# A change to a kernel

A Trainium2 kernel in raw Bass. Each change is traced through the code before it is run; then its result is given, and at the end why.

## The inputs

From the reference program:

~~~python
D_MODEL = 1024
BATCH = 1
SEQ = 256
DEPTH = 2
N_A = DEPTH // 2
N_B = DEPTH - N_A
GLA_HEADS = 4
GLA_DK = (D_MODEL // 2) // GLA_HEADS
GLA_DV = D_MODEL // GLA_HEADS
GLA_GATE_RANK = 16
GLA_TAU = 16.0
GLA_CHUNK = 64
GLA_COLS = (GLA_HEADS * GLA_DK, GLA_HEADS * GLA_DK, GLA_HEADS * GLA_DV, GLA_HEADS * GLA_DV, GLA_GATE_RANK)
GLA_SPLITS = list(np.cumsum(GLA_COLS)[:-1].tolist())
GLA_IN = int(sum(GLA_COLS))
DIFF_HEADS = 8
DIFF_DH = 64
DIFF_VD = 2 * DIFF_DH
Q_BLOCK = 128
MLP_HIDDEN = 4 * D_MODEL
NORM_EPS = 1e-6
DEPTH_2 = 1
MEM_LEN = 256
EPS = 1e-6
NEG_INF = -1e30
CONV_DIM = D_MODEL
CONV_KERNEL = 31
SSD_INNER = 2 * D_MODEL
SSD_HEAD_DIM = 64
SSD_HEADS = SSD_INNER // SSD_HEAD_DIM
SSD_GROUPS = 4
SSD_STATE = 128
SSD_CONV = 4
SSD_CHUNK = 128
SSD_XBC = SSD_INNER + 2 * SSD_GROUPS * SSD_STATE
ATTN_HEADS = 16
ATTN_KV_HEADS = 4
ATTN_HEAD_DIM = 64
ATTN_DIM = ATTN_HEADS * ATTN_HEAD_DIM
ATTN_KV_DIM = ATTN_KV_HEADS * ATTN_HEAD_DIM
ATTN_WINDOW = 128
def setup_inputs(seed=0):
    out = dict(first_inputs(seed))
    for name, value in second_inputs(seed + 1).items():
        if name != "x":
            out[name + "_2"] = value
    return out
def setup_inputs(seed=0):
    import zlib
    import numpy as np
    out = dict(_drawn_inputs(seed))
    spreads = {}
    factors = {'a_head_norm': 4.422,
     'kv_norm': 6.182,
     'k_norm': 8.0,
     'b_norm': 8.0,
     'b_q_norm': 8.0,
     'b_lambda': 8.0,
     'b_head_norm': 7.392,
     'rel_table_2': 8.0,
     'norm_mix_2': 8.0,
     'gate_bias_2': 8.0,
     'conv_dw_b_2': 8.0,
     'conv_ln_g_2': 8.0,
     'conv_ln_b_2': 25.029,
     'ssd_conv_b_2': 8.0,
     'ssd_D_2': 64.0,
     'ssd_norm_g_2': 8.0,
     'attn_q_norm_2': 8.0,
     'attn_k_norm_2': 8.0,
     'attn_sinks_2': 33.061,
     'norm_xattn_2': 8.0,
     'norm_mem_2': 8.0,
     'xattn_q_norm_2': 8.0,
     'xattn_k_norm_2': 8.0,
     'norm_mlp_2': 6.603}
    for name, (base, spread) in spreads.items():
        noise = np.random.default_rng([zlib.crc32(name.encode()), seed]).standard_normal(out[name].shape)
        drawn = base * np.exp(spread * noise) if base else spread * noise
        out[name] = __import__('jax').numpy.asarray(drawn.astype(out[name].dtype))
    for name, factor in factors.items():
        out[name] = (out[name] * factor).astype(out[name].dtype)
    return out
~~~

## The kernel

This version passes the check below. Parts that the changes do not touch are left out, as marked.

~~~python
from contextlib import ExitStack
import numpy as np
import concourse.bass as bass
from concourse import mybir
F32 = mybir.dt.float32
F32R = mybir.dt.float32r
BF16 = mybir.dt.bfloat16
ALU = mybir.AluOpType
ACT = mybir.ActivationFunctionType
AX = mybir.AxisListType
P = 128
D = 1024
T = 256
KC = D // P
NT = T // P
EPS = 1e-6
NEG = -1e30
GLA_HEADS, GLA_RANK, GLA_TAU = 4, 16, 16.0
DIFF_HEADS, DIFF_DH = 8, 64
# ... lines 20 to 25 stand in the diff
HID_GROUPS = 4
BAND = 3 * P
XZ = [("xbc", n // 5 * 3 + n % 5 // 2) if n % 5 % 2 == 0 else ("z", n // 5 * 2 + n % 5 // 2) for n in range(40)]
def taps_of(chunks):
    pairs = [chunks[i:i + 2] for i in range(0, len(chunks), 2)]
    return [(i, k) for pair in pairs for k in range(TAPS) for i in pair]
DVE_TAPS, POOL_TAPS = taps_of([6, 7]), taps_of([0, 1, 2, 3, 4, 5])
PAIR_ADDS = TAPS - 1
DOWN = [[(k, n) for k in (j // 2 * 2, j // 2 * 2 + 1) for n in range(j % 2 * 4, j % 2 * 4 + 4)] for j in range(4)]
DOWN += [[(k, n) for n in (2 * p, 2 * p + 1) for k in range(4, 8)] for p in range(4)]
DIFF_OUT = [[(k, n) for k in (j // 2 * 2, j // 2 * 2 + 1) for n in range(j % 2 * 4, j % 2 * 4 + 4)] for j in range(6)]
# ... lines 37 to 51 left out
HI_SLOTS = 4
BANKS = 4
# ... lines 54 to 65 left out
PARAMS = [
# ... lines 67 to 70 left out
    ("xq_norm", 2), ("xk_norm", 2), ("norm_mlp2", 8), ("dt_bias", SSD_HEADS), ("A_log", SSD_HEADS),
    ("sinks", SWA_HEADS), ("b_lambda", 4 * DIFF_DH), ("w_z", KC * GLA_RANK), ("w_dt", KC * SSD_HEADS),
# ... lines 73 to 78 left out
CONSTS = [("ident", P), ("bones", P), ("upto", P), ("after", P), ("oh", BAND)]
CCOL, NCON = {}, 0
for _name, _width in CONSTS:
    CCOL[_name] = NCON
# ... lines 83 to 86 left out
def program(nc, w_d, par_d, con_d, gm_d, x_d, mem_d, band_d, out_d):
    ctx = ExitStack()
    with ctx:
        def sb(name, shape, dt=F32):
            return ctx.enter_context(nc.sbuf_tensor(name, shape, dt))
        def sem(name):
            return ctx.enter_context(nc.semaphore(name))
        raw = sb("raw", [P, RING, 2, D])
        w_hi = sb("w_hi", [P, HI_SLOTS, KC, P], F32R)
        w_lo = sb("w_lo", [P, HI_SLOTS, KC, P], BF16)
        H = sb("H", [P, KC, T])
        par = sb("par", [P, NPAR])
        con = sb("con", [P, NCON])
        ones = sb("ones", [P, P])
        ident_b = sb("ident_b", [P, P], BF16)
        later_b = sb("later_b", [P, P], BF16)
        eps = sb("eps", [P, 1])
        one = sb("one", [P, 1])
        sumsq = sb("sumsq", [P, T])
        sqtmp = sb("sqtmp", [P, T])
        lnt = sb("lnt", [P, 2, T])
        lnt_tok = sb("lnt_tok", [P, NT])
        rstd = sb("rstd", [P, T])
        rstd_mem = sb("rstd_mem", [P, T])
        rtok = sb("rtok", [P, NT])
        rtok_mem = sb("rtok_mem", [P, NT])
        hn_sqb = sb("hn_sqb", [P, 2, T])
        hn_rb = sb("hn_rb", [P, 2, T])
        gains = sb("gains", [P, 16])
        ARENA = 20480
        arena = sb("arena", [P, ARENA])
        ps = ctx.enter_context(nc.psum_tensor("ps", [P, 8, 512], F32))
        class XSet:
            def __init__(self, name):
                self.both = sb(name + "_both", [P, KC, 2, T], F32R)
                self.hi, self.lo = self.both[:, :, 0], self.both[:, :, 1]
                self.bf = sb(name + "_bf", [P, KC, T], BF16)
# ... lines 124 to 127 left out
        def ccol(name, rows=P, n=P):
            return con[0:rows, CCOL[name]:CCOL[name] + n]
        ident, bones, upto_m, after_m = ccol("ident"), ccol("bones"), ccol("upto"), ccol("after")
        class Cut:
            def __init__(self, at=0):
                self.at = at
            def __call__(self, *shape, rows=P):
                n = int(np.prod(shape))
                a = arena[0:rows, self.at:self.at + n]
# ... lines 137 to 148 left out
        g_v = cut(NT, D)
        g_gate = cut(KC, T)
        g_la = cut(NT, 512)
        g_lt = cut(NT, 512)
        decayed_at = cut.at
        g_ke = cut(2, (LEVELS + 1) * P)
        g_qe = cut(2, (LEVELS + 1) * P)
        g_kx, g_qx = cut(GLA_HEADS, P), cut(GLA_HEADS, P)
        g_sm = cut((LEVELS + 1) * P)
        g_att = cut(GLA_HEADS, 3, P)
        g_z = cut(T, rows=GLA_RANK + 1 + 15)
        small_hi, small_lo = sb("small_hi", [P, KC * SSD_HEADS], F32R), sb("small_lo", [P, KC * SSD_HEADS], BF16)
# ... lines 161 to 166 stand in the diff
        g_ro = cut(2, T)
        cut = Cut()
        m_relu, m_sq = cut(2, T), cut(2, T)
        cut = Cut(1024)
        d_k, d_q = cut(DIFF_HEADS, T), cut(DIFF_HEADS, T)
        d_v = cut(NT, D)
        d_p = cut(2, 2, T)
        d_a0 = cut(2, T)
        d_a = cut(2, T)
        d_at = cut(2, T)
# ... lines 177 to 182 left out
        w_row = cut(BAND, rows=SWA_HEADS)
        cut = Cut(0)
        s_small = cut(12, NT * SSD_HEADS)
# ... lines 186 to 198 left out
        s_xd = cut(2, NT, 512)
# ... lines 200 to 209 left out
        w_v = cut(NT, 256)
# ... lines 211 to 219 left out
        x_v = cut(NT, D)
# ... lines 221 to 235 left out
        set_done, bf_set, pad_set = sem("set_done"), sem("bf_set"), sem("pad_set")
        sq_step = sem("sq_step")
        stat_mm, ln_done, rstd_done = sem("stat_mm"), sem("ln_done"), sem("rstd_done")
        sq_done = sem("sq_done")
        hn_sq, hn_mm, hn_ln, hn_r, hn_out = [sem("hn_" + n) for n in ("sq", "mm", "ln", "r", "out")]
        out_done = sem("out_done")
        band_set, band_mm, band_out, band_in = sem("band_set"), sem("band_mm"), sem("band_out"), [sem("band_in0"), sem("band_in1")]
        dve_step = sem("dve_step")
        act_step = sem("act_step")
        ga = {n: sem("g_" + n) for n in ("z", "zs", "logit", "abs", "sp", "la", "d", "e", "qk", "s", "m", "silu",
                                         "c", "x", "o", "sq", "og", "n", "r", "on")}
# ... lines 247 to 253 stand in the diff
        xa = {n: sem("x_" + n) for n in ("sq", "mm", "r", "out", "s", "max", "p", "n", "t", "pt", "o")}
        block = ctx.enter_context(nc.Block())
        def stat_rstd():
            return ps[:, 6, 0:T]
        def stat_tok():
            return ps[:, 6, T:T + NT]
        def down_sums(n):
            return ps[:, 4 + n // 2, n % 2 * T:(n % 2 + 1) * T]
        def down_pair(p):
            return ps[:, 4 + p, :].rearrange("p (n t) -> p n t", n=2)
# ... lines 264 to 267 left out
        def diff_sums(n):
            return gate_sums(n)
        def gla_out(h):
            return ps[:, (2, 2, 4, 6)[h], :]
        def gla_sums(h):
            return ps[:, (3, 3, 5, 7)[h], 0:T]
        def head_sums_at(k):
            return ps[:, 2 if DIFF_HEADS <= k < 2 * DIFF_HEADS or k >= HN_Q else 4 + k % 2, 0:T]
        def diff_scores_at():
            return ps[:, DIFF_BANK:DIFF_BANK + 2, :]
        def diff_norm_at(h):
# ... lines 279 to 284 stand in the diff
            return ps[:, 6, i % 2 * T:(i % 2 + 1) * T]
        def swa_scores_at():
            return ps[:, SWA_BANK:SWA_BANK + 2, :]
        @block.sync
        def _(sp):
            sp.dma_start(pcol("a_norm", 0, KC), par_d[:, 0:KC]).then_inc(norm_in, 16)
            for half in range(2):
                sp.dma_start(H[:, 4 * half:4 * half + 4], x_d[:, 4 * half:4 * half + 4]).then_inc(in_done[half], 16)
            for s in range(RING):
                sp.dma_start(raw[:, s].rearrange("p a b -> p (a b)"), w_d[s]).then_inc(slab_in[s], 16)
                if s == 0:
                    sp.dma_start(par[:, KC:], par_d[:, KC:]).then_inc(par_done, 16)
                if s == 1:
                    sp.dma_start(con[:], con_d).then_inc(con_done, 16)
# ... lines 299 to 311 left out
        def _(pe):
# ... lines 313 to 334 left out
            def opening_chunk(c, j, X, build, evicted):
                s, bank, late = j % HI_SLOTS, j % BANKS, (6, 7)
# ... lines 337 to 352 left out
                products(late)
                rests(late).then_inc(gemm_done, 1)
            def token_half(c, X, build, banks=BANKS):
                t = c % 2
                first, bank = c - t, c % banks
                s = slice(first % HI_SLOTS, first % HI_SLOTS + 2)
                at = slice(t * P, (t + 1) * P)
# ... lines 360 to 393 left out
            def stats(nu, row, tok):
# ... lines 395 to 399 left out
                if tok:
                    for t in range(NT):
# ... lines 402 to 438 left out
            for k in range(KC):
                at = slice(k * GLA_RANK, k * GLA_RANK + P)
# ... lines 441 to 443 left out
            for k in range(KC):
                at = slice(k * GLA_RANK, k * GLA_RANK + P)
# ... lines 446 to 450 left out
            for t in range(NT):
# ... lines 452 to 454 left out
            def decays(u):
                h, t = u // 2, u % 2
                if u == 0:
                    pe.wait_ge(mask_done, 16)
                    pe.wait_ge(ga["la"], NT)
# ... lines 460 to 465 left out
            def scores(u):
# ... lines 467 to 471 left out
                at = slice(t * P, (t + 1) * P)
# ... lines 473 to 488 left out
            def attend(h):
# ... lines 490 to 496 left out
                for half in range(2):
                    f = slice(h * T + half * P, h * T + (half + 1) * P)
# ... lines 499 to 503 left out
            def head_norm(h):
                pe.wait_ge(ga["sq"], h + 1)
# ... lines 506 to 552 left out
            mm(ps[0:SWA_HEADS, 7, 0:BAND], par[0:33, PCOL["rel"]:PCOL["rel"] + SWA_HEADS], con[0:33, CCOL["oh"]:CCOL["oh"] + BAND],
# ... lines 554 to 563 left out
            def diff_scores(u):
# ... lines 565 to 569 left out
                for c in range(2):
                    rows = slice(64 * c, 64 * c + 64)
                    mm(s[:, c, 0:(t + 1) * P], d_q[rows, h, t * P:(t + 1) * P], d_k[rows, h, 0:(t + 1) * P],
# ... lines 573 to 576 left out
            def diff_norm(h):
                pe.wait_ge(da["sq"], h + 1)
                mm(diff_norm_at(h), ones[:], d_sq[:, h % 2], start=True, stop=True).then_inc(da["n"], 1)
            def out_squares(j):
# ... lines 581 to 584 left out
                for i, part in enumerate(parts):
                    for a, (k, n) in enumerate(part, len(part) * i):
                        pe.wait_ge(XB.lo_done, KC * XB_DO + k + 1)
                        mm(diff_sums(n), w_hi[:, s, a], XB.hi[:, k], start=k == 0 and n % 2 == 0, stop=False)
                        mm(diff_sums(n), w_hi[:, s, a], XB.lo[:, k], start=False, stop=False)
                    pe.wait_ge(lo_done, c + 1)
                    for a, (k, n) in enumerate(part, len(part) * i):
                        pe.wait_ge(XB.bf_done, KC * XB_DO + k + 1)
                        last = mm(diff_sums(n), w_lo[:, s, a], XB.bf[:, k], start=False, stop=k == KC - 1 and n % 2 == 1)
                    if i + 1 < len(parts):
                        last.then_inc(da["half"], 1)
# ... lines 596 to 602 stand in the diff
                h, t = u // 2, u % 2
                if u + 1 < 2 * DIFF_HEADS:
                    diff_scores(u + 1)
                b = 6 + h % 2
                pe.wait_ge(da["a"], u + 1)
                if u:
                    pe.wait_ge(da["at"], u)
                if t == 0 and h >= 2:
                    pe.wait_ge(da["on"], h - 1)
                for k in range(t + 1):
                    last = nc.tensor.transpose(ps[:, b, k * P:(k + 1) * P], d_a[:, u % 2, k * P:(k + 1) * P], ident)
# ... lines 614 to 636 left out
            for k in range(KC):
                mm(ps[0:SSD_HEADS, 4, 0:T], dt_hi[:, k], XA.hi[:, k], start=k == 0, stop=False)
                mm(ps[0:SSD_HEADS, 4, 0:T], dt_hi[:, k], XA.lo[:, k], start=False, stop=False)
            for k in range(KC):
                last = mm(ps[0:SSD_HEADS, 4, 0:T], dt_lo[:, k], XA.bf[:, k], start=False, stop=k == KC - 1)
# ... lines 642 to 645 left out
            for t in range(NT):
                last = nc.tensor.transpose(ps[:, 5, t * SSD_HEADS:(t + 1) * SSD_HEADS], dt_rows[:, t * P:(t + 1) * P],
                                           ident[0:SSD_HEADS, 0:SSD_HEADS])
            last.then_inc(sa["dt"], 1)
            chunks(C_CONV + 3, 5, XA, None)
            for c0, n in ((C_CONV + 8, 1), (C_XZ, 4)):
                with pe.Fori(0, n) as r:
                    for j in range(8):
                        chunk(c0 + 8 * r + j, c0 + j, XA, None)
            chunks(C_XZ + 32, 4, XA, None)
            pe.wait_ge(sa["da"], 1)
            da_m = s_small[:, 6]
# ... lines 658 to 663 stand in the diff
            pe.wait_ge(ca["add"], len(POOL_TAPS) // 2 // TAPS * PAIR_ADDS)
            for k in range(KC):
                last = mm(ps[:, 5, 0:T], ones[:], c_out[:, k], start=k == 0, stop=k == KC - 1)
            last.then_inc(ca["mean"], 1)
            chunks(C_XZ + 36, 2, XA, None)
            pe.wait_ge(ca["sq"], 1)
            for k in range(KC):
                last = mm(ps[:, 5, T:2 * T], ones[:], c_in[:, k, 0:T], start=k == 0, stop=k == KC - 1)
            last.then_inc(ca["var"], 1)
            chunks(C_XZ + 38, 2, XA, None)
            def ssd_group(g, c0):
# ... lines 675 to 691 left out
                for t in range(NT):
                    if g or t:
                        pe.wait_ge(sa["xd"], 3 * g + 2 * t)
                    if g and t == 0:
                        pe.wait_ge(sa["r"], g)
                    for k in range(4):
                        last = nc.tensor.transpose(ps[:, 4, k * P:(k + 1) * P], s_xbc[:, 4 * g + k, t * P:(t + 1) * P], ident)
                    last.then_inc(sa["x"], 1)
                    if g:
                        fill(1 + t)
                def quad(q, t):
                    n = (2 * g + q) * NT + t
                    if n:
# ... lines 705 to 711 stand in the diff
                    last.then_inc(sa["c"], 1)
                for q in range(2):
                    for t in range(NT):
                        quad(q, t)
                        fill(3 + 2 * q + t)
                        n = (2 * g + q) * NT + t
                        pe.wait_ge(sa["sc"], n + 1)
                        pe.wait_ge(sa["xd"], 3 * g + 3)
                        if n >= 2 and t == 0:
                            pe.wait_ge(sa["yd"], 2 * (2 * g + q))
                        for i in range(4):
                            half = slice(64 * (i % 2), 64 * (i % 2) + 64)
                            ch = i // 2
                            last = mm(ps[half, 6, ch * T + t * P:ch * T + (t + 1) * P],
                                      s_xd[:, g % 2, t, (4 * q + i) * 64:(4 * q + i + 1) * 64], s_sc[:, n % 2, i * P:(i + 1) * P],
                                      start=True, stop=True)
                        if t == 1:
                            for ch in range(2):
                                cc = 2 * q + ch
# ... lines 731 to 738 stand in the diff
                    n = 4 * g + k
                    pe.wait_ge(sa["sq"], n + 1)
# ... lines 741 to 746 stand in the diff
            ssd_group(2, C_YB0)
            ssd_group(3, C_YB0)
            pe.wait_ge(bank_free, C_YB1)
            chunks(C_YB1, 8, XB, XB_SSD + 1)
            pe.wait_ge(bank_free, C_SWA)
            def pair_sums(k):
                pe.wait_ge(xa["sq"], k + 1)
                if k >= 2:
                    pe.wait_ge(xa["r"], k - 1)
                if 0 < k < X_HEADS:
# ... lines 757 to 778 left out
            for g in range(SWA_KV):
                for i in range(2):
                    last = mm(ps[64 * i:64 * i + 64, 6 + g // 2, g % 2 * T:(g % 2 + 1) * T], ident[:, 64 * (g % 2):64 * (g % 2) + 64],
                              w_k2[:, g // 2], start=True, stop=True)
            last.then_inc(wa["dup"], 1)
            def swa_scores(u):
# ... lines 785 to 790 left out
                for i in range(2):
                    rows = slice(64 * i, 64 * i + 64)
                    last = mm(swa_scores_at()[:, i, 0:(t + 1) * P], w_q[rows, p, t * P:(t + 1) * P], w_kd[rows, p // 2, 0:(t + 1) * P],
# ... lines 794 to 796 left out
            for u in range(2 * SWA_PAIRS):
# ... lines 798 to 803 left out
                for i in range(2):
                    for k in range(t + 1):
                        last = nc.tensor.transpose(ps[:, 6, (2 * i + k) * P:(2 * i + k + 1) * P], w_p[:, u % 2, i, k * P:(k + 1) * P], ident)
# ... lines 807 to 811 left out
                for i in range(2):
                    half = slice(64 * i, 64 * i + 64)
# ... lines 814 to 830 left out
            def x_scores(h):
# ... lines 832 to 835 left out
                for t in range(NT):
# ... lines 837 to 841 left out
            for h in range(X_HEADS):
# ... lines 843 to 847 left out
                for k in range(2):
                    for t in range(NT):
                        last = nc.tensor.transpose(ps[:, 6, k * T + t * P:k * T + (t + 1) * P], x_p[:, h % 2, t, k * P:(k + 1) * P], ident)
# ... lines 851 to 855 left out
                for half in range(2):
                    f = slice(h * T + half * P, h * T + (half + 1) * P)
# ... lines 858 to 863 left out
        def _(act):
            A = nc.scalar.activation
# ... lines 866 to 868 left out
            def done(ins):
                ins.then_inc(act_step, 1)
                step[0] += 1
                act.wait_ge(act_step, step[0])
            def cut_hi(c, j):
# ... lines 874 to 882 left out
                nc.scalar.copy(w_hi[:, j % HI_SLOTS].rearrange("p k n -> p (k n)"),
                               raw[:, j // 2 % RING, j % 2]).then_inc(hi_done, 1)
            def operand(X, build, k, src, gain=None):
                if gain is None:
                    nc.scalar.copy(X.hi[:, k], src).then_inc(X.hi_done, 1)
                    nc.scalar.copy(X.bf[:, k], src).then_inc(X.bf_done, 1)
# ... lines 889 to 891 left out
            def rms(nu, to, to_tok=None):
                act.wait_ge(stat_mm, nu + 1)
                if to_tok is not None:
                    A(lnt_tok[:], stat_tok(), ACT.Ln, bias=eps[:, 0:1], scale=1.0 / D)
                done(A(lnt[:, 0], stat_rstd(), ACT.Ln, bias=eps[:, 0:1], scale=1.0 / D))
# ... lines 897 to 904 left out
            def head_rstd(k):
                act.wait_ge(hn_mm, k + 1)
                A(lnt[:, k % 2], head_sums_at(k), ACT.Ln, bias=eps[:, 0:1], scale=1.0 / 64).then_inc(hn_ln, 1)
# ... lines 908 to 910 left out
                A(hn_rb[:, k % 2], lnt[:, k % 2], ACT.Exp, scale=-0.5).then_inc(hn_r, 1)
# ... lines 912 to 951 left out
            for k in range(KC):
                act.wait_ge(in_done[k // 4], 16)
                A(XA.hi[:, k], H[:, k], ACT.Copy, scale=pcol("a_norm", k)).then_inc(XA.hi_done, 1)
            for c in range(2):
                cut_hi(c, c)
            for k in range(KC):
                A(XA.bf[:, k], H[:, k], ACT.Copy, scale=pcol("a_norm", k)).then_inc(XA.bf_done, 1)
            cut_hi(2, 2)
            act.wait_ge(par_done, 16)
            nc.scalar.copy(z_hi, pcol("w_z", 0, Z_COLS)).then_inc(split_hi, 1)
# ... lines 962 to 967 stand in the diff
                    act.wait_ge(set_done, 1)
                    rms(0, rstd, rtok)
            for t in range(NT):
                act.wait_ge(ga["logit"], t + 1)
                done(A(g_lt[:, t], ps[:, 4 + t, :], ACT.Abs))
                done(A(g_lt[:, t], g_lt[:, t], ACT.Exp, scale=-1.0))
                A(g_lt[:, t], g_lt[:, t], ACT.Ln, bias=one[:, 0:1]).then_inc(ga["sp"], 1)
            def value(c):
                t, at = c % 2, (c - C_GV) // 2 * T
                if c == C_GV:
# ... lines 978 to 984 left out
            def cross_copy(h):
                act.wait_ge(ga["c"], h + 1)
                nc.scalar.copy(g_att[:, h, 2], ps[:, 3, T:T + P]).then_inc(ga["x"], 1)
            def out_sq(h):
# ... lines 989 to 991 left out
                A(g_sq.rearrange("p a b -> p (a b)"), gla_out(h), ACT.Square).then_inc(ga["sq"], 1)
            def out_rstd(h):
                act.wait_ge(ga["n"], h + 1)
                done(A(lnt[:, h % 2], gla_sums(h), ACT.Ln, bias=eps[:, 0:1], scale=1.0 / 256))
                if h >= 2:
                    act.wait_ge(ga["on"], h - 1)
                A(g_ro[:, h % 2], lnt[:, h % 2], ACT.Exp, scale=-0.5).then_inc(ga["r"], 1)
            def out_operand(h):
                act.wait_ge(ga["on"], h + 1)
# ... lines 1001 to 1057 left out
            nc.scalar.copy(w_row, ps[0:SWA_HEADS, 7, 0:BAND]).then_inc(band_set, 1)
            act.wait_ge(band_set, 1)
            act.dma_start(band_d.rearrange("p h b -> h p b"), w_row.unsqueeze(1).to_broadcast([SWA_HEADS, P, BAND])).then_inc(band_out, 16)
# ... lines 1061 to 1084 left out
            def diff_sq(i):
# ... lines 1086 to 1088 left out
                A(d_sq[:, i % 2], ps[:, 6 + i % 2, T:2 * T], ACT.Square).then_inc(da["sq"], 1)
            def diff_rstd(i):
                act.wait_ge(da["n"], i + 1)
                done(A(d_ln[:, i % 2], diff_norm_at(i), ACT.Ln, bias=eps[:, 0:1], scale=1.0 / P))
                if i >= 2:
                    act.wait_ge(da["on"], i - 1)
                A(d_ro[:, i % 2], d_ln[:, i % 2], ACT.Exp, scale=-0.5).then_inc(da["r"], 1)
            def diff_operand(i):
                act.wait_ge(da["on"], i + 1)
                act.wait_ge(gemm_done, C_DVQ + Q_AT[-1] + 1)
                operand(XB, XB_DO, i, d_on[:, i])
            def diff_exp(u):
# ... lines 1101 to 1104 left out
                for c in range(2):
                    ins = A(d_p[:, u % 2, c, 0:(t + 1) * P], diff_scores_at()[:, c, 0:(t + 1) * P], ACT.Exp,
                            bias=d_st[:, u % 2, c:c + 1], accum_out=d_st[:, u % 2, 2 + c:3 + c])
                ins.then_inc(da["p"], 1)
# ... lines 1109 to 1112 left out
            for u in range(2 * DIFF_HEADS):
# ... lines 1114 to 1117 left out
                nc.scalar.copy(d_at[:, u % 2, 0:(t + 1) * P], ps[:, 6 + h % 2, 0:(t + 1) * P]).then_inc(da["at"], 1)
# ... lines 1119 to 1143 left out
            nc.scalar.copy(dt_hi.rearrange("p k h -> p (k h)"), pcol("w_dt", 0, KC * SSD_HEADS)).then_inc(split_hi, 1)
# ... lines 1145 to 1152 left out
            A(s_small[:, 4, 0:SSD_HEADS], pcol("A_log", 0, SSD_HEADS), ACT.Exp)
            A(s_small[:, 3], s_small[:, 2], ACT.Ln, bias=one[:, 0:1]).then_inc(sa["dta"], 1)
            products = iter(POOL_TAPS)
            def conv_products(n):
                for _ in range(n):
# ... lines 1158 to 1162 left out
                    if k == 0:
                        A(c_out[:, i], c_in[:, i, 0:T], ACT.Identity, bias=pcol("conv_b", i), scale=w).then_inc(ca["prod"], 1)
# ... lines 1165 to 1180 left out
            def xbc_silu(n):
                act.wait_ge(sa["tap"], SSD_TAPS * (n + 1))
                A(s_xbc[:, n], s_tap[:, n % 2], ACT.Silu, bias=pcol("ssd_conv_b", n)).then_inc(sa["silu"], 1)
            def xz_silu(n):
                which, i = XZ[n]
                if which == "xbc":
                    xbc_silu(i)
                else:
                    act.wait_ge(bank_free, C_XZ + n + 1)
                    A(s_z[:, i], s_z[:, i], ACT.Silu).then_inc(sa["z"], 1)
            def xz(n0, n1):
                for n in range(n0, n1):
                    cut_hi(C_XZ + n + AHEAD, C_XZ + n + AHEAD)
                    if n >= 2:
# ... lines 1195 to 1204 stand in the diff
            done(A(lnt[:, 0], ps[:, 5, T:2 * T], ACT.Ln, bias=eps[:, 0:1], scale=1.0 / D))
            A(lnt[:, 1], lnt[:, 0], ACT.Exp, scale=-0.5).then_inc(ca["r"], 1)
            xz(39, 40)
            xz_silu(38)
            xz_silu(39)
            act.wait_ge(sa["bias"], 1)
            A(s_small[:, 9, 0:SSD_HEADS], s_small[:, 8, 0:SSD_HEADS], ACT.Exp).then_inc(sa["dte"], 1)
            cut_hi(C_YA + AHEAD, C_YA + AHEAD)
            act.wait_ge(ca["norm"], 1)
            for k in range(KC):
                A(c_out[:, k], c_out[:, k], ACT.Silu, bias=pcol("ln_b", k), scale=pcol("ln_g", k)).then_inc(ca["silu"], 1)
# ... lines 1216 to 1220 left out
            def gate_sigmoid(branch, n, x):
                A(x[:, n], x[:, n], ACT.Sigmoid, bias=pcol("gate_bias", KC * branch + n)).then_inc(gate_done, 1)
# ... lines 1223 to 1227 left out
            def ssd_group(g, c0):
# ... lines 1229 to 1235 left out
                for i in range(3):
# ... lines 1237 to 1240 left out
                    ins = nc.scalar.copy(s_cb[:, i], ps[:, 7, i * P:(i + 1) * P])
                ins.then_inc(sa["cbs"], 1)
                for i in range(3):
                    fill(i)
                for q in range(2):
                    for t in range(NT):
                        n = (2 * g + q) * NT + t
                        act.wait_ge(sa["c"], n + 1)
                        if n >= 2:
                            act.wait_ge(sa["sc"], n - 1)
                        for i in range(4):
                            h = t * SSD_HEADS + 8 * g + 4 * q + i
                            ins = A(s_e[:, n % 2, i * P:(i + 1) * P], ps[:, 5, i * P:(i + 1) * P], ACT.Exp, bias=s_small[:, 7, h:h + 1])
                        ins.then_inc(sa["e"], 1)
# ... lines 1255 to 1258 left out
                    if 2 * g + q:
                        act.wait_ge(sa["yd"], 2 * (2 * g + q))
                    for ch in range(2):
                        ins = A(s_eb[:, ch], ps[:, 3, ch * P:(ch + 1) * P], ACT.Exp)
                    ins.then_inc(sa["eb"], 1)
                    for ch in range(2):
                        n = 4 * g + 2 * q + ch
                        act.wait_ge(sa["yd"], n + 1)
                        if n >= 2:
                            act.wait_ge(sa["n"], n - 1)
                        A(s_sq[:, n % 2], s_xbc[:, n], ACT.Square).then_inc(sa["sq"], 1)
                act.wait_ge(sa["n"], 4 * g + 4)
                done(A(lnt[:, 0], ps[:, 4, 0:T], ACT.Ln, bias=eps[:, 0:1], scale=1.0 / 512))
                if g:
                    act.wait_ge(sa["on"], 4 * g)
                A(s_rg[:], lnt[:, 0], ACT.Exp, scale=-0.5).then_inc(sa["r"], 1)
            def ssd_operand(half, used):
                act.wait_ge(gemm_done, used)
                for k in range(KC):
                    act.wait_ge(sa["on"], KC * half + k + 1)
# ... lines 1279 to 1290 left out
            def pair_sq(k, c, src):
# ... lines 1292 to 1294 left out
                A(x_sq[:, k % 2].rearrange("p a b -> p (a b)"), src.rearrange("p a b -> p (a b)"), ACT.Square).then_inc(xa["sq"], 1)
            def pair_rstd(k):
                act.wait_ge(xa["mm"], k + 1)
                done(A(lnt[:, k % 2], pair_sums_at(k), ACT.Ln, bias=eps[:, 0:1], scale=1.0 / 256))
# ... lines 1299 to 1327 left out
            nc.scalar.copy(w_kd.rearrange("p a b -> p (a b)"), ps[:, 6:8, :].rearrange("p a b -> p (a b)")).then_inc(wa["kd"], 1)
            def swa_exp(u):
                t = u % 2
                act.wait_ge(wa["m"], u + 1)
                for i in range(2):
                    w = w_p[:, u % 2, i, 0:(t + 1) * P]
                    A(w, w, ACT.Exp, bias=w_st[:, u % 2, 2 + i:3 + i],
                      accum_out=w_st[:, u % 2, 4 + i:5 + i])
                A(w_st[:, u % 2, 8:10], w_st[:, u % 2, 6:8], ACT.Exp).then_inc(wa["p"], 1)
            def swa_out(p):
                act.wait_ge(wa["o"], p + 1)
                nc.scalar.copy(w_o[:, p], ps[:, OUT_BANKS[p % 2], 0:T]).then_inc(wa["out"], 1)
            swa_exp(0)
            for u in range(2 * SWA_PAIRS):
# ... lines 1342 to 1345 left out
                for i in range(2):
                    ins = nc.scalar.copy(w_pt[:, u % 2, i, 0:(t + 1) * P], ps[:, 6, 2 * i * P:(2 * i + t + 1) * P])
                ins.then_inc(wa["pt"], 1)
# ... lines 1349 to 1387 left out
            def x_exp(h):
# ... lines 1389 to 1391 left out
                for t in range(NT):
                    ins = A(x_p[:, h % 2, t], ps[:, 4 + h % 2, t * T:(t + 1) * T], ACT.Exp, bias=x_st[:, h % 2, t:t + 1],
                            accum_out=x_st[:, h % 2, 2 + t:3 + t])
                ins.then_inc(xa["p"], 1)
            x_exp(0)
            for h in range(X_HEADS):
# ... lines 1398 to 1402 left out
                nc.scalar.copy(x_pt[:, h % 2].rearrange("p a b -> p (a b)"), ps[:, 6, :]).then_inc(xa["pt"], 1)
# ... lines 1404 to 1413 left out
        def _(dve):
            V = nc.vector
            TT, TS, STT = V.tensor_tensor, V.tensor_scalar, V.scalar_tensor_tensor
            step = [0]
            def done(ins):
                ins.then_inc(dve_step, 1)
                step[0] += 1
                dve.wait_ge(dve_step, step[0])
            def cut_lo(c, j):
# ... lines 1423 to 1425 left out
                TT(w_lo[:, j % HI_SLOTS].rearrange("p k n -> p (k n)"), raw[:, j // 2 % RING, j % 2],
                   w_hi[:, j % HI_SLOTS].rearrange("p k n -> p (k n)").bitcast(F32), ALU.subtract).then_inc(lo_done, 1)
# ... lines 1428 to 1430 left out
            def operand_lo(X, n, k, src, gain=None):
                dve.wait_ge(X.hi_done, n)
                hi = X.hi[:, k].bitcast(F32)
                if gain is None:
                    TT(X.lo[:, k], src, hi, ALU.subtract).then_inc(X.lo_done, 1)
                else:
                    STT(X.lo[:, k], src, gain, hi, ALU.mult, ALU.subtract).then_inc(X.lo_done, 1)
            def scaled(c, j, to, banks=BANKS):
                TT(to, got(c, j, banks), rstd[:], ALU.mult).then_inc(bank_free, 1)
# ... lines 1440 to 1448 left out
            def residual(c0, X, build, gain):
                for n in range(8):
                    c = c0 + n
                    cut_lo(c + AHEAD, c + AHEAD)
                    TT(H[:, n], got(c, c), H[:, n], ALU.add).then_inc(bank_free, 1)
# ... lines 1454 to 1456 left out
            def head_out(k, x, gain):
                dve.wait_ge(hn_r, k + 1)
                STT(x, x, gain, hn_rb[:, k % 2], ALU.mult, ALU.mult).then_inc(hn_out, 1)
# ... lines 1460 to 1462 left out
            def add_pair(pair, sums):
                h = H[:, 2 * pair:2 * pair + 2]
                TT(h, sums, h, ALU.add).then_inc(bank_free, 2)
# ... lines 1466 to 1468 left out
            def last_squares(nu):
                done(TT(hn_sqb[:], H[:, 6:8], H[:, 6:8], ALU.mult))
                done(TT(hn_sqb[:, 0], hn_sqb[:, 0], hn_sqb[:, 1], ALU.add))
                dve.wait_ge(sq_step, (2 * KC - 1) * nu + POOL_SQUARES)
                TT(sumsq[:], sumsq[:], hn_sqb[:, 0], ALU.add).then_inc(sq_step, 2 * KC - 1 - POOL_SQUARES)
# ... lines 1474 to 1515 left out
            TT(z_lo, pcol("w_z", 0, Z_COLS), z_hi.bitcast(F32), ALU.subtract).then_inc(split_lo, 1)
            for n in range(8):
# ... lines 1518 to 1524 left out
                if n == 4:
                    dve.wait_ge(ga["z"], 1)
                    dve.wait_ge(ga["zs"], 1)
                    TT(g_z[0:GLA_RANK], ps[0:GLA_RANK, 7, 0:T], rstd[0:GLA_RANK], ALU.mult).then_inc(ga["zs"], 1)
            for t in range(NT):
                dve.wait_ge(ga["sp"], t + 1)
                STT(g_la[:, t], ps[:, 4 + t, :], 0.0, g_lt[:, t], ALU.min, ALU.subtract).then_inc(ga["la"], 1)
            dve.wait_ge(mask_done, 16)
            def decayed(u):
                h, t = u // 2, u % 2
                at = slice(t * P, (t + 1) * P)
# ... lines 1536 to 1541 left out
                TT(qe[:, lo:lo + LEVELS], e[:, lo:lo + LEVELS], q.to_broadcast([P, LEVELS, P]), ALU.mult)
                if t == 0:
                    TT(g_kx[:, h], e[:, 0], g_k[:, h, at], ALU.mult)
                else:
                    TT(g_qx[:, h], e[:, LEVELS], g_q[:, h, at], ALU.mult)
                TT(e[:, lo:lo + LEVELS], e[:, lo:lo + LEVELS], k.to_broadcast([P, LEVELS, P]), ALU.mult).then_inc(ga["qk"], 1)
            def merge(u):
# ... lines 1549 to 1552 left out
                done(TT(g_sm, ps[:, 6:8, :].rearrange("p a b -> p (a b)"), g_pairs, ALU.mult))
                V.tensor_reduce(g_att[:, h, t], g_sm.rearrange("p (l i) -> p i l", i=P), AX.X, ALU.add).then_inc(ga["m"], 1)
            def gated(h):
                dve.wait_ge(ga["sq"], h + 1)
# ... lines 1557 to 1560 left out
                TT(g_og[:, h % 2], gla_out(h).rearrange("p (a t) -> p a t", a=2), g_gate[:, 2 * h:2 * h + 2], ALU.mult).then_inc(ga["og"], 1)
# ... lines 1562 to 1588 left out
            TT(g_og[:, 1], g_og[:, 1], g_ro[:, 1].unsqueeze(1).to_broadcast([P, 2, T]), ALU.mult).then_inc(ga["on"], 1)
# ... lines 1590 to 1608 left out
            done(TT(d_lp, lp[:, :, 0], lp[:, :, 1], ALU.mult))
# ... lines 1610 to 1635 left out
            done(TT(d_lam[:, 4:5], d_lam[:, 3:4], d_lam[:, 2:3], ALU.subtract))
# ... lines 1637 to 1642 left out
            def diff_head(h):
                dve.wait_ge(da["r"], h + 1)
                STT(d_on[:, h], ps[:, 6 + h % 2, T:2 * T], gains[:, 3:4], d_ro[:, h % 2], ALU.mult, ALU.mult).then_inc(da["on"], 1)
# ... lines 1646 to 1697 left out
            TT(dt_lo.rearrange("p k h -> p (k h)"), pcol("w_dt", 0, KC * SSD_HEADS),
               dt_hi.rearrange("p k h -> p (k h)").bitcast(F32), ALU.subtract).then_inc(split_lo, 1)
# ... lines 1700 to 1716 left out
            def conv_in(i):
                dve.wait_ge(ca["sig"], i + 1)
                TT(c_in[:, i, TAPS - 1:], c_in[:, i, TAPS - 1:], c_tmp[:, i % 2], ALU.mult).then_inc(ca["in"], 1)
            for n in range(16):
# ... lines 1721 to 1728 left out
                if n == 0:
                    dve.wait_ge(sa["dtf"], 1)
                    TT(dt_rows, ps[0:SSD_HEADS, 4, 0:T], rstd[0:SSD_HEADS], ALU.mult).then_inc(sa["dts"], 1)
                if n == 1:
                    dve.wait_ge(sa["dt"], 1)
                    for t in range(NT):
                        at = slice(t * SSD_HEADS, (t + 1) * SSD_HEADS)
                        ins = TT(s_small[:, 0, at], ps[:, 5, at], pcol("dt_bias", 0, SSD_HEADS), ALU.add)
                    ins.then_inc(sa["dtx"], 1)
                if n == 2:
                    dve.wait_ge(sa["dta"], 1)
                    done(STT(s_small[:, 5], s_small[:, 0], 0.0, s_small[:, 3], ALU.max, ALU.add))
                    for t in range(NT):
                        at = slice(t * SSD_HEADS, (t + 1) * SSD_HEADS)
                        ins = STT(s_small[:, 6, at], s_small[:, 5, at], -1.0, s_small[:, 4, 0:SSD_HEADS], ALU.mult, ALU.mult)
                    ins.then_inc(sa["da"], 1)
# ... lines 1745 to 1747 left out
            def xz(n0, n1):
                for n in range(n0, n1):
# ... lines 1750 to 1754 left out
                    else:
                        if i >= 2:
                            dve.wait_ge(sa["silu"], i - 1)
                        TT(s_pad[:, i % 2, SSD_TAPS - 1:], got(c, c), rstd[:], ALU.mult).then_inc(bank_free, 1)
# ... lines 1759 to 1767 left out
                                STT(to, x, w, ssd_tap_sums(i), ALU.mult, ALU.add).then_inc(sa["tap"], 1)
                                if k < SSD_TAPS - 1:
                                    conv_taps(1)
                    if which == "z":
                        conv_taps(2)
            xz(0, 36)
            dve.wait_ge(sa["cs"], 1)
            done(TS(s_small[:, 7], ps[:, 4, 128:128 + NT * SSD_HEADS], -1.0, None, ALU.mult))
            TT(s_small[:, 8, 0:SSD_HEADS], ps[:, 4, 256:256 + SSD_HEADS], s_small[:, 7, 0:SSD_HEADS], ALU.add).then_inc(sa["bias"], 1)
            dve.wait_ge(ca["mean"], 1)
# ... lines 1778 to 1784 stand in the diff
                    scaled(C_YA + m - 1, C_YA + m - 1, merged[:, m - 1], 2)
            dve.wait_ge(ca["r"], 1)
            dve.wait_ge(ca["xc"], 1)
            TT(c_out, c_out, lnt[:, 1].unsqueeze(1).to_broadcast([P, KC, T]), ALU.mult).then_inc(ca["norm"], 1)
            for k in range(KC):
                if k % 3 == 0:
                    ya_fill(k // 3)
                operand_lo(XB, KC * XB_CONV + k + 1, k, c_out[:, k])
            sums = [0]
            def into_merged(c, n, gate, first, banks=BANKS):
                if first:
                    TT(merged[:, n], got(c, c, banks), gate, ALU.mult).then_inc(bank_free, 1)
                else:
                    TT(hn_sqb[:, n % 2], got(c, c, banks), gate, ALU.mult).then_inc(bank_free, 1)
                    dve.wait_ge(bank_free, c + 1)
                    TT(merged[:, n], merged[:, n], hn_sqb[:, n % 2], ALU.add).then_inc(merged_done, 1)
# ... lines 1801 to 1809 left out
            def ssd_group(g, c0):
# ... lines 1811 to 1817 left out
                def heads(x, by):
                    return x.rearrange("p (h d) -> p h d", h=8), by.unsqueeze(2).to_broadcast([P, 8, 64])
                fill(0)
                for t in range(NT):
                    dve.wait_ge(sa["x"], NT * g + t + 1)
                    at = t * SSD_HEADS + 8 * g
                    x, by = heads(ps[:, 4, :], s_small[:, 5, at:at + 8])
                    TT(s_xd[:, g % 2, t].rearrange("p (h d) -> p h d", h=8), x, by, ALU.mult).then_inc(sa["xd"], 1)
                    if t == 0:
# ... lines 1827 to 1829 left out
                        TT(s_xd2[:, g % 2].rearrange("p (h d) -> p h d", h=8), x, by, ALU.mult).then_inc(sa["xd"], 1)
                    fill(1 + t)
                for q in range(2):
                    qq = 2 * g + q
                    for t in range(NT):
                        n = qq * NT + t
# ... lines 1836 to 1839 left out
                        TT(s_sc[:, n % 2].rearrange("p (h l) -> p h l", h=4), s_e[:, n % 2].rearrange("p (h l) -> p h l", h=4),
                           s_cb[:, t].unsqueeze(1).to_broadcast([P, 4, P]), ALU.mult).then_inc(sa["sc"], 1)
                        fill(3 + 2 * q + t)
                    dve.wait_ge(sa["y"], qq + 1)
                    dve.wait_ge(sa["eb"], qq + 1)
                    for ch in range(2):
                        n = 4 * g + 2 * q + ch
                        STT(s_xbc[:, n], s_xbc[:, n], pcol("ssd_D", n), ps[:, 6, ch * T:(ch + 1) * T], ALU.mult, ALU.add)
                        ins = TT(s_off[:, ch], ps[:, 2, ch * P:(ch + 1) * P], s_eb[:, ch], ALU.mult)
                    done(ins)
                    for ch in range(2):
                        n = 4 * g + 2 * q + ch
                        ins = TT(s_xbc[:, n, P:T], s_xbc[:, n, P:T], s_off[:, ch], ALU.add)
                    done(ins)
                    dve.wait_ge(sa["z"], 16)
                    for ch in range(2):
                        n = 4 * g + 2 * q + ch
                        TT(s_xbc[:, n], s_xbc[:, n], s_z[:, n], ALU.mult).then_inc(sa["yd"], 1)
                fill(7)
                dve.wait_ge(sa["r"], g + 1)
                for k in range(4):
                    n = 4 * g + k
                    STT(s_xbc[:, n], s_xbc[:, n], pcol("ssd_norm", n), s_rg[:], ALU.mult, ALU.mult).then_inc(sa["on"], 1)
# ... lines 1863 to 1881 left out
            def s_chunk(m):
# ... lines 1883 to 1893 left out
                elif m < S_XV:
                    dve.wait_ge(rstd_done, 6)
                    TT(x_k[:, m - S_XK], got(c, c, 2), rstd_mem[:], ALU.mult).then_inc(bank_free, 1)
# ... lines 1897 to 1910 left out
            def swa_max(u):
# ... lines 1912 to 1922 left out
                done(TT(st[:, 0:2], st[:, 0:2], pcol("sinks", 2 * p, 2), ALU.max))
                done(TS(st[:, 2:4], st[:, 0:2], -1.0, None, ALU.mult))
                TT(st[:, 6:8], st[:, 2:4], pcol("sinks", 2 * p, 2), ALU.add).then_inc(wa["m"], 1)
            def swa_weights(u):
                st = w_st[:, u % 2]
                dve.wait_ge(wa["p"], u + 1)
                done(TT(st[:, 10:12], st[:, 4:6], st[:, 8:10], ALU.add))
                done(V.reciprocal(st[:, 12:14], st[:, 10:12]))
                for i in range(2):
                    x = w_p[:, u % 2, i, 0:(u % 2 + 1) * P]
                    ins = TS(x, x, st[:, 12 + i:13 + i], None, ALU.mult)
                ins.then_inc(wa["r"], 1)
# ... lines 1935 to 1973 left out
            for h in range(X_HEADS):
# ... lines 1975 to 1979 left out
                for t in range(NT):
                    ins = TS(x_p[:, h % 2, t], x_p[:, h % 2, t], st[:, 4 + t:5 + t], None, ALU.mult)
                ins.then_inc(xa["n"], 1)
# ... lines 1983 to 1988 left out
        def _(pool):
# ... lines 1990 to 2038 left out
            for h in range(GLA_HEADS - 1):
                pool.wait_ge(ga["og"], h + 1)
                pool.wait_ge(ga["r"], h + 1)
                G.tensor_tensor(g_og[:, h % 2], g_og[:, h % 2], g_ro[:, h % 2].unsqueeze(1).to_broadcast([P, 2, T]),
                                ALU.mult).then_inc(ga["on"], 1)
# ... lines 2044 to 2064 left out
            pool.wait_ge(sa["on"], 4 * SSD_GROUPS)
            pool.dma_start(x_mem, mem_d).then_inc(mem_in, 16)
            def bias(u):
# ... lines 2068 to 2075 left out
            for u in range(2 * SWA_PAIRS):
                bias(u)
# ... lines 2078 to 2080 left out
def constants():
    i = np.arange(P)
    con = np.zeros((P, NCON), np.float32)
    def put(name, a):
        con[0:a.shape[0], CCOL[name]:CCOL[name] + a.shape[1]] = a
    put("ident", np.eye(P))
# ... lines 2087 to 2108 left out
    return con, np.concatenate(ranges + pairs, 1).astype(np.float32)
# ... lines 2110 to 2115 left out
    def squares(w, orders=DOWN):
# ... lines 2117 to 2144 left out
def parameters(x):
# ... lines 2146 to 2151 left out
    def rows(v):
# ... lines 2153 to 2166 left out
    for name, v in (("dt_bias", x["ssd_dt_bias_2"][0]), ("A_log", x["ssd_A_log_2"][0]), ("sinks", x["attn_sinks_2"][0]),
                    ("b_lambda", x["b_lambda"][0])):
        put(name, rows(v))
# ... lines 2170 to 2172 left out
    put("w_dt", b[:, 7168:7200].reshape(KC, P, SSD_HEADS).transpose(1, 0, 2).reshape(P, -1))
# ... lines 2174 to 2176 left out
def kernel(**inputs):
# ... lines 2178 to 2180 left out
    con, masks = constants()
    arrays = {
        "weights": stream(x),
        "params": parameters(x),
        "consts": con,
# ... lines 2186 to 2196 left out
~~~

## The check

Each version is built for the chip and then run in the instruction-level simulator with its race detector on. The run must end, and the outputs must be finite and agree with the reference within bounds. A version can fail by a data race, a semaphore race, a deadlock, NaN or inf, wrong values, a read of memory that it has not written, or a refusal by the build. The simulator fills memory that was never written with NaN and refuses most reads of bytes that still belong to an earlier tile. The race detector takes semaphore waits and drains, with what follows from them, as order. Queue order serves between TensorE's matmuls and transposes, except in the row-tile case below; on another engine it does not order a compute instruction's write after an earlier compute instruction's read, whatever the distance. It also counts as data races, when nothing orders them, two engines on one PSUM bank and 32-partition quadrant, reads included; two matmuls from different row tiles of one tiling mode into one bank and quadrant; and two Pool instructions in which different Q7 cores both read or both write the same 16 partitions, the cores being counted from each operand's start partition. A wait on an engine's compute instruction covers its earlier compute instructions. Most reads of SBUF or PSUM bytes last written under another tensor's name are refused, padding included.

## Change 1, to the kernel above

~~~diff
--- before.py
+++ after.py
@@ -20,6 +20,7 @@
 LAMBDA_INIT = 0.8 - 0.6 * float(np.exp(-0.3))
 TAPS, SSD_TAPS = 31, 4
 SSD_HEADS, SSD_GROUPS = 32, 4
+ROWS = 3 * SSD_HEADS
 SWA_HEADS, SWA_KV, SWA_DH = 16, 4, 64
 SWA_PAIRS = SWA_HEADS // 2
 X_HEADS = 4
@@ -161,6 +162,8 @@
         z_hi, z_lo = small_hi[:, 0:Z_COLS], small_lo[:, 0:Z_COLS]
         dt_hi, dt_lo = [x[:].rearrange("p (k h) -> p k h", k=KC) for x in (small_hi, small_lo)]
         dt_rows = sqtmp[0:SSD_HEADS]
+        row_parts = sb("row_parts", [ROWS, T], BF16)
+        row_pick = sb("row_pick", [ROWS, SSD_HEADS], BF16)
         x_squares = arena[:, decayed_at:decayed_at + 4 * T].rearrange("p (a b) -> p a b", a=2)
         g_sq = cut(2, T)
         g_og = cut(2, 2, T)
@@ -247,7 +250,7 @@
         da = {n: sem("d_" + n) for n in ("s", "max", "p", "a", "t", "at", "o", "sq", "n", "r", "on", "lam", "lame", "half")}
         ca = {n: sem("c_" + n) for n in ("sig", "in", "tap", "prod", "add", "mean", "xc", "sq", "var", "r", "norm", "silu")}
         sa = {n: sem("s_" + n) for n in ("tap", "silu", "z", "dtf", "dts", "dt", "dtx", "dta", "dte", "da", "cs", "bias", "x", "xd", "cb", "cbs", "c", "e",
-                                         "sc", "y", "yd", "sq", "n", "r", "on", "eb")}
+                                         "sc", "y", "yd", "sq", "n", "r", "on", "eb", "row1", "rest1", "row2", "row3")}
         merged_done = sem("merged_done")
         gate_done = sem("gate_done")
         wa = {n: sem("w_" + n) for n in ("dup", "kd", "s", "ss", "max", "m", "p", "r", "t", "pt", "o", "out")}
@@ -279,6 +282,8 @@
             return ps[:, 6 + h % 2, 0:T]
         def pair_sums_at(k):
             return ps[:, 2 if k < X_HEADS else 4 + k % 2, 0:T]
+        def row_sums():
+            return ps[0:ROWS, 4, :].rearrange("p (a b) -> p a b", a=4)[:, 0:4:3]
         def tap_sums(i):
             return ps[:, 7, i % 2 * T:(i % 2 + 1) * T]
         def ssd_tap_sums(i):
@@ -596,7 +601,7 @@
                 last.then_inc(gemm_done, 1)
             for i in range(DVQ_AHEAD):
                 v_or_q(i)
-            pe.wait_ge(bf_set, 2)
+            pe.wait_ge(bf_set, 3)
             pe.wait_ge(band_set, 1)
             diff_scores(0)
             for u in range(2 * DIFF_HEADS):
@@ -658,6 +663,10 @@
             for t in range(NT):
                 at = slice(t * SSD_HEADS, (t + 1) * SSD_HEADS)
                 mm(ps[:, 4, 128 + t * SSD_HEADS:128 + (t + 1) * SSD_HEADS], upto_m, da_m[:, at], start=True, stop=True)
+            for t in range(NT):
+                for i in range(3):
+                    mm(row_sums()[i * SSD_HEADS:(i + 1) * SSD_HEADS, t], da_m[:, t * SSD_HEADS:(t + 1) * SSD_HEADS], upto_m,
+                       start=True, stop=True)
             last = mm(ps[:, 4, 256:256 + SSD_HEADS], ones[:], da_m[:, 0:SSD_HEADS], start=True, stop=True)
             last.then_inc(sa["cs"], 1)
             pe.wait_ge(ca["tap"], len(DVE_TAPS))
@@ -705,7 +714,7 @@
                         pe.wait_ge(sa["e"], n)
                     for i in range(4):
                         h = 8 * g + 4 * q + i
-                        mm(ps[:, 5, i * P:(i + 1) * P], da_m[:, t * SSD_HEADS + h:t * SSD_HEADS + h + 1].to_broadcast([P, P]), upto_m,
+                        mm(ps[:, 5, i * P:(i + 1) * P], row_pick[:, h:h + 1].to_broadcast([ROWS, P]), row_parts[:, t * P:(t + 1) * P],
                            start=i == 0, stop=False)
                     last = mm(ps[:, 5, :].rearrange("p (h l) -> p h l", h=4), later_b[:], ident_b[:].unsqueeze(1).to_broadcast([P, 4, P]),
                               start=False, stop=True)
@@ -731,8 +740,8 @@
                                 mm(ps[:, 2, ch * P:(ch + 1) * P], s_xd2[:, g % 2, cc * P:(cc + 1) * P], s_cb[:, 2], start=True, stop=True)
                                 h = 8 * g + 2 * cc
                                 for i in range(2):
-                                    col = da_m[:, SSD_HEADS + h + i:SSD_HEADS + h + i + 1].to_broadcast([P, 64])
-                                    last = mm(ps[64 * i:64 * i + 64, 3, ch * P:(ch + 1) * P], col, upto_m, start=True, stop=True)
+                                    last = mm(ps[64 * i:64 * i + 64, 3, ch * P:(ch + 1) * P], row_pick[:, h + i:h + i + 1].to_broadcast([ROWS, 64]),
+                                              row_parts[:, P:T], start=True, stop=True)
                             last.then_inc(sa["y"], 1)
                 fill(7)
                 for k in range(4):
@@ -741,6 +750,7 @@
                     last = mm(ps[:, 4, 0:T], ones[:], s_sq[:, n % 2], start=k == 0, stop=k == 3)
                     last.then_inc(sa["n"], 1)
             pe.wait_ge(sa["bias"], 1)
+            pe.wait_ge(sa["row3"], 1)
             pe.wait_ge(bank_free, C_YA)
             ssd_group(0, C_YA)
             ssd_group(1, C_YA)
@@ -962,6 +972,10 @@
             act.wait_ge(con_done, 16)
             nc.scalar.copy(ident_b[:], ident).then_inc(bf_set, 1)
             A(later_b[:], after_m, ACT.Copy, scale=NEG).then_inc(bf_set, 1)
+            for i in range(3):
+                rows = slice(i * SSD_HEADS, (i + 1) * SSD_HEADS)
+                ins = nc.scalar.copy(row_pick[rows], con[rows, CCOL["ident"] + i * SSD_HEADS:CCOL["ident"] + (i + 1) * SSD_HEADS])
+            ins.then_inc(bf_set, 1)
             for n in range(8):
                 cut_hi(n + AHEAD, n + AHEAD)
                 if n == 0:
@@ -1195,10 +1209,16 @@
                         xz_silu(n - 2)
                     conv_products(4 + (n % 3 == 0))
             xz(0, 37)
+            act.wait_ge(sa["bias"], 1)
+            nc.scalar.copy(row_parts.rearrange("p (t l) -> p t l", t=NT), row_sums()).then_inc(sa["row1"], 1)
             act.wait_ge(ca["xc"], 1)
             for k in range(KC):
                 ins = A(c_in[:, k, 0:T], c_out[:, k], ACT.Square)
             ins.then_inc(ca["sq"], 1)
+            act.wait_ge(sa["rest1"], 1)
+            for rows in (slice(SSD_HEADS, 2 * SSD_HEADS), slice(2 * SSD_HEADS, ROWS)):
+                ins = nc.scalar.copy(row_parts[rows], hn_rb[rows, 0])
+            ins.then_inc(sa["row2"], 1)
             xz(37, 39)
             log_exp()
             act.wait_ge(ca["var"], 1)
@@ -1778,7 +1798,13 @@
             for k in range(KC):
                 ins = STT(c_out[:, k], ps[:, 5, 0:T], -1.0 / D, c_out[:, k], ALU.mult, ALU.add)
             ins.then_inc(ca["xc"], 1)
+            dve.wait_ge(sa["row1"], 1)
+            TT(hn_rb[0:ROWS, 0].rearrange("p (t l) -> p t l", t=NT), row_sums(), row_parts.rearrange("p (t l) -> p t l", t=NT),
+               ALU.subtract).then_inc(sa["rest1"], 1)
             xz(36, 40)
+            dve.wait_ge(sa["row2"], 1)
+            late = slice(2 * SSD_HEADS, ROWS)
+            TT(row_parts[late], hn_rb[late, 0], row_parts[late], ALU.subtract).then_inc(sa["row3"], 1)
             def ya_fill(m):
                 cut_lo(C_YA + m + AHEAD, C_YA + m + AHEAD)
                 if m:
~~~

### Trace

1. The hunks, in order.
- `ROWS = 96`.
- New SBUF tensors `row_parts` [96, 256] and `row_pick` [96, 32], both bf16.
- New semaphores `row1`, `rest1`, `row2`, `row3`.
- `row_sums()`: bank 4, partitions 0:96, column blocks 0:128 and 384:512.
- PE `bf_set` wait goes from 2 to 3.
- PE: six fp32 matmuls into `row_sums()`, before the `sa["cs"]` increment.
- `quad`: operands become `row_pick` and `row_parts`, output still bank 5.
- The bank 3 matmuls get the same operands.
- PE waits on `row3` before the first `ssd_group`.
- ACT: three copies from `con` into `row_pick`, one more `bf_set` increment.
- ACT: bank 4 copied to `row_parts` (`row1`), then `hn_rb[:, 0]` rows copied into it (`row2`).
- DVE: a subtract into `hn_rb[0:96, 0]` (`rest1`) and a subtract into `row_parts[64:96]` (`row3`).

2. `bf_set`. ACT increments it three times in queue order: `ident_b`, `later_b`, then the last `row_pick` copy. A wait on an engine's compute instruction covers its earlier compute instructions, so the PE wait for 3 covers all five copies, and it precedes the SSD section. One engine feeds the printed increments, so each value names one instruction. Any other waiter stands in lines left out. The copies start at partitions 0, 32 and 64, same for input and output, 32 partitions each. Row 32i+j of `row_pick` has a 1 in column j. `act.wait_ge(con_done, 16)` stands just above them.

3. Bank 4 columns. `a=4` gives blocks of 128, and `0:4:3` picks blocks 0 and 3. The existing sums use 128:160, 160:192 and 256:288, disjoint from 0:128 and 384:512. Every matmul there has `start=True, stop=True`. The Trainium skill, "PSUM — Partial Sum Buffer", states that such a matmul clears written-bits, not data, so the earlier columns stay readable. Each new matmul has K=128, M=32, N=128, with output at partitions 0, 32, 64: column tiles of one row range, ordered by the TensorE queue. All 96 by 256 elements are written before `sa["cs"]`.

4. Was bank 4, columns 0:128, still being read earlier? DVE reads `ps[0:SSD_HEADS, 4, 0:T]` for `dt_rows` at n == 0 and increments `sa["da"]` at n == 2. `pe.wait_ge(sa["da"], 1)` precedes the new matmuls and covers that earlier DVE read. Chunks rotate over `BANKS = 4`, banks 0 to 3, so they stay out of bank 4.

5. Two engines on bank 4. The order of readers:
- DVE waits `cs`, reads 128:192 and 256:288, increments `bias`.
- ACT waits `bias` ≥ 1, reads `row_sums()`, increments `row1`.
- DVE waits `row1`, reads `row_sums()`, increments `rest1`.
- DVE later increments `row3`, and PE waits for it before the `ssd_group` transposes into `ps[:, 4, ...]`.
Does ACT read bank 4 in between otherwise? The printed `xz`, squares and `ps[:, 5, T:2 * T]` read do not. The chain is strict, which removes the bank conflict.

6. `row_parts` accesses. ACT writes all of it (`row1`). DVE reads it after `row1`. ACT rewrites rows 32:96 after `rest1`, which also orders this write after its own first write and after the DVE read. DVE waits `row2`, then reads and writes rows 64:96 in place. PE reads only after `row3`. Each write has a wait between it and the earlier read.

7. `hn_rb[0:96, 0]`, the borrowed scratch, [96, 256] fp32, written under its own name before it is read. Earlier users are the ACT write in `head_rstd` and the DVE read in `head_out`. The ACT writes of the earlier layer precede `row1` on the ACT queue, so `dve.wait_ge(sa["row1"], 1)` covers them. The earlier DVE reads in `head_out` need a wait, since queue order does not serve: `done(TS(s_small[:, 7], ...))` waits on a later DVE instruction and so covers them. In the other direction, ACT reads `hn_rb` after `rest1`; DVE reads rows 64:96 after `row2`, which follows `rest1`, so its own write is complete. The next `head_rstd` write must follow the `row3` instruction. ACT waits `ca["norm"]`, incremented by a DVE instruction after `row3` in the queue, and that wait comes before the attention section. Where the `head_rstd` calls stand is left out; the `d_q`, `d_k` and `w_q` sections lie outside this window.

8. Deadlock? ACT order: `xz(0, 37)`, wait `bias`, `row1`, wait `xc`, `sq`, wait `rest1`, `row2`, `xz(37, 39)`. DVE order: `xz(0, 36)`, `cs`, `bias`, `mean`, `xc`, wait `row1`, `rest1`, `xz(36, 40)`, wait `row2`.
- ACT already waited on `xc` at this point, and `xc` follows `bias` on DVE, so the `bias` wait adds no cycle.
- `row1` needs ACT `xz(0, 37)`, whose last trip n = 36 does `xz_silu(34)` and `cut_hi` of chunk 36 + AHEAD. The silu needs DVE n ≤ 34, done. In the passing code ACT finishes `xz(0, 37)` before `sq`, PE waits `sq` before chunks 38 and 39 only, so chunks 36 and 37 could in principle be needed. `cut_hi(c)` waits are left out; with 4 slots it reuses the slot of chunk 32 + AHEAD, at most a chunk that PE issues after `mean`. PE needs for chunk 36 its `cut_lo`, issued AHEAD trips early inside DVE `xz(0, 36)`, and the bank freed by DVE trip 32. Neither lies behind the `row1` wait.
- `rest1` needs only `row1`. `row2` needs `xc` and `rest1`, both before DVE `xz(36, 40)`, so ACT reaches `xz(37, 39)` freely.
- `row3` follows `xz(36, 40)`, as `bank_free` reaching `C_YA` does. No new cycle appears.

9. Values. With `lhsT = da_m[:, t block]` and `rhs = upto_m`, S[h, l] = sum over s of da[s, h]·upto[s, l], the same quantity the old broadcast matmul put in every row. The three row groups hold hi = bf16(S), mid = bf16(S − hi) and lo = bf16(S − hi − mid). For rows 64:96 the last subtract takes `hn_rb` = S − hi minus mid. Three 8-bit significands give about 24 bits. Column h of `row_pick` selects rows h, 32+h, 64+h, and the matmul adds them in fp32. For g=0, q=0, i=0, h = 0; for g=3, q=1, i=3, h = 31, inside 32 columns. The t index moves to `row_parts[:, t * P:(t + 1) * P]`. The bank 3 matmuls used the `SSD_HEADS` offset, t = 1, matched by `P:T`; h + i peaks at 24 + 6 + 1 = 31.

10. Operand legality. New matmuls have bf16 on both sides, K = 96 from partition 0. Are these a different row tile from the K = 128 `later_b` matmul in bank 5? Both start at partition 0, so the tile row position is the same. The first DVE subtract has one PSUM input and one SBUF input, from partition 0. The second has two SBUF inputs that both start at partition 64, the same quadrant, as the Trainium skill, "VectorE: DVE Perf Modes", requires. The 64-row ACT copy is split into two 32-partition pieces. No narrow dtype is written to PSUM. The bf16 outputs are elementwise, with no accumulator.

11. Space grows by 512 + 64 bytes per partition and four semaphores; the totals cannot be formed from the printed lines.

12. Weighing. No certain fault was found. The riskiest new access is the ACT read of bank 4 between two DVE reads, closed by `act.wait_ge(sa["bias"], 1)` and `dve.wait_ge(sa["row1"], 1)`; next is the reuse of `hn_rb`, closed by the `done` wait and `ca["norm"]`. Remaining doubt lies in the omitted waits and the limits on space and semaphores. The forecast is a pass.

Verdict before the run: it passes the check (chance of passing: 80 in 100).

### Result

The version passed the check. It also gave the right result on a Trainium2 chip.

## Why change 1 passed

A near version failed with a data race:

~~~text
PsumBankConflict: PSUM bank conflict (core 0): DVE READ(ps) and the earlier Activation READ(ps) both use PSUM bank 4, partitions 0-31, and nothing orders them: the earlier instruction is Activation instruction #923 and engine DVE is only synchronized with Activation instructions through #919.
Prior Instruction I-13575 : ACT TensorCopy wait:S[s_cs]>=1 out=[dt.bfloat16@row_parts_set:[[256, 96], [1, 256]]] in=[dt.float32@ps_set+2048:[[4096, 96], [384, 2], [1, 128]]]  update:S[s_row1]++1
[cut]
~~~

From that version to this one:

~~~diff
--- before.py
+++ after.py
@@ -1210,5 +1210,5 @@
                     conv_products(4 + (n % 3 == 0))
             xz(0, 37)
-            act.wait_ge(sa["cs"], 1)
+            act.wait_ge(sa["bias"], 1)
             nc.scalar.copy(row_parts.rearrange("p (t l) -> p t l", t=NT), row_sums()).then_inc(sa["row1"], 1)
             act.wait_ge(ca["xc"], 1)
~~~

The most exposed place is PSUM bank 4, partitions 0:96, where the change adds a ScalarE read of `row_sums()` beside two existing VectorE reads, `ps[:, 4, 128:128 + NT * SSD_HEADS]` and `ps[:, 4, 256:256 + SSD_HEADS]`. The columns are disjoint (0:128 and 384:512 against 128:192 and 256:288), which does not help. The Trainium skill, "PSUM — Partial Sum Buffer", states that two engines on one bank and quadrant collide, read against read and at different columns included.

`act.wait_ge(sa["bias"], 1)` keeps the copy right. `bias` is incremented by the second VectorE read, and `done(...)` completed the first. `dve.wait_ge(sa["row1"], 1)` then holds the subtract behind the copy, and `pe.wait_ge(sa["row3"], 1)` holds the transposes behind both.

The near version waits on `sa["cs"]`, which orders the copy after the matmuls only. VectorE also starts on `dve.wait_ge(sa["cs"], 1)`, so both engines are released together. The message shows this: I-13575 carries `wait:S[s_cs]>=1`, reads `ps_set+2048` with `[384, 2], [1, 128]`, which is `row_sums()`, and is Activation #923 while DVE is synchronized through #919 only. The DVE instruction is cut from the message; it is likely the read into `s_small[:, 7]`, the first after that wait. The near version on a chip: not run.

The trace in hindsight. Step 5 decided it: the chain `cs`, `bias`, `row1`, `rest1`, `row3` on bank 4, with `bias` being the wait that the near version lacks. One sentence is false as written: step 10 says that the new matmuls have bf16 on both sides and K = 96, which holds only for the rewritten matmuls on `row_pick` and `row_parts`; the six added matmuls into `row_sums()` take the fp32 `da_m` and `upto_m` with K = 128, as steps 1 and 3 state. Step 2 rested on left-out `bf_set` waiters, step 7 on the left-out `head_rstd` calls, and step 8 on the left-out waits of `cut_hi` and `chunk` and the unprinted `AHEAD`; its claim about chunk 36 was a guess. The result settles these, the K = 96 row tile question of step 10 and the space and semaphore limits of step 11: the build accepted the kernel, the run ended without a reported race, and the values were right, on the chip too.

To carry over. When a change adds a PSUM read on another engine to a bank and quadrant that already has a reader, check that the new read is ordered after the last earlier reader, by a wait on its semaphore or by a chain of waits that leads back to it, not only after the matmul that produced the data. Disjoint columns of one bank and quadrant do not separate two engines, even when both only read.
